# A change to a kernel

A Trainium2 kernel in Tile. Each change is traced through the code before it is run; then its result is given, and at the end why.

## The inputs

From the reference program:

~~~python
D_MODEL = 1024
BATCH = 1
SEQ = 2048
DEPTH = 1
GRID_W = 64
CTX_LEN = 256
N_FOURIER_GROUPS = 4
FOURIER_GROUP_DIM = 128
FOURIER_WIDTH = N_FOURIER_GROUPS * FOURIER_GROUP_DIM
NA_HEADS = 8
HEAD_DIM = 64
NA_WIDTH = NA_HEADS * HEAD_DIM
IN_WIDTH = FOURIER_WIDTH + 3 * NA_WIDTH
WIN_ROWS = 8
WIN_COLS = 16
N_BRANCHES = 2
D_FF = 4 * D_MODEL
ROPE_THETA = 10000.0
NORM_EPS = 1e-6
N_MOD = 6
kernel_name = "hybrid_fourier_natten_dit_block"
_drawn_inputs = setup_inputs
def setup_inputs(seed: int = 0) -> dict:
    key = jax.random.key(seed)
    ks = jax.random.split(key, 20)
    nrm = lambda k, shape, s: jax.random.normal(k, shape, jnp.float32) * s
    return {
        "x": nrm(ks[0], (BATCH, SEQ, D_MODEL), 1.0),
        "c": nrm(ks[1], (BATCH, D_MODEL), 1.0),
        "ctx": nrm(ks[2], (BATCH, CTX_LEN, D_MODEL), 1.0),
        "c_ctx": nrm(ks[3], (D_MODEL,), 1.0),
        "w_ada": nrm(ks[4], (DEPTH, D_MODEL, N_MOD * D_MODEL), D_MODEL ** -0.5),
        "b_ada": nrm(ks[5], (DEPTH, N_MOD * D_MODEL), 0.02),
        "norm1_g": 1.0 + nrm(ks[6], (DEPTH, D_MODEL), 0.02),
        "norm2_g": 1.0 + nrm(ks[7], (DEPTH, D_MODEL), 0.02),
        "w_in": nrm(ks[8], (DEPTH, D_MODEL, IN_WIDTH), D_MODEL ** -0.5),
        "q_norm_g": 1.0 + nrm(ks[9], (DEPTH, HEAD_DIM), 0.02),
        "k_norm_g": 1.0 + nrm(ks[10], (DEPTH, HEAD_DIM), 0.02),
        "rpb": nrm(ks[11], (DEPTH, NA_HEADS, 2 * WIN_ROWS - 1, 2 * WIN_COLS - 1), 0.1),
        "w_branch_gate": nrm(ks[12], (DEPTH, D_MODEL, N_BRANCHES * D_MODEL), D_MODEL ** -0.5),
        "w_fourier_out": nrm(ks[13], (DEPTH, FOURIER_WIDTH, D_MODEL), FOURIER_WIDTH ** -0.5),
        "w_attn_out": nrm(ks[14], (DEPTH, NA_WIDTH, D_MODEL), NA_WIDTH ** -0.5),
        "w_out": nrm(ks[15], (DEPTH, D_MODEL, D_MODEL), D_MODEL ** -0.5),
        "w_mlp1": nrm(ks[16], (DEPTH, D_MODEL, D_FF), D_MODEL ** -0.5),
        "w_mlp2": nrm(ks[17], (DEPTH, D_FF, D_MODEL), D_FF ** -0.5),
    }
def setup_inputs(seed=0):
    import zlib
    import numpy as np
    out = dict(_drawn_inputs(seed))
    spreads = {}
    factors = {'norm1_g': 8.0, 'norm2_g': 3.38, 'q_norm_g': 8.0, 'k_norm_g': 8.0, 'rpb': 8.0}
    for name, (base, spread) in spreads.items():
        noise = np.random.default_rng([zlib.crc32(name.encode()), seed]).standard_normal(out[name].shape)
        drawn = base * np.exp(spread * noise) if base else spread * noise
        out[name] = __import__('jax').numpy.asarray(drawn.astype(out[name].dtype))
    for name, factor in factors.items():
        out[name] = (out[name] * factor).astype(out[name].dtype)
    return out
~~~

## The kernel

This version passes the check below. Parts that the changes do not touch are left out, as marked.

~~~python
from contextlib import ExitStack, nullcontext
import concourse.bass as bass
import concourse.tile as tile
from concourse import mybir
from concourse.masks import make_identity
from concourse._compat import with_exitstack
# ... lines 7 to 12 stand in the diff
AX = mybir.AxisListType
PSUM = bass.MemoryType.PSUM
DRAM = bass.MemoryType.DRAM
D = 1024
S = 2048
C = 256
KT = D // 128
# ... lines 20 to 36 left out
def view(t, off, dims):
    return bass.AP(tensor=t.tensor, offset=t.offset + off, ap=[list(t.ap[0])] + [list(d) for d in dims])
# ... lines 39 to 41 left out
def dit_block(ctx: ExitStack, tc: tile.TileContext, a, out, taps=None, upto=9):
    nc = tc.nc
    act, dve, pool, pe, sp = nc.scalar, nc.vector, nc.gpsimd, nc.tensor, nc.sync
    def sbuf(name, side="left"):
        return tc.alloc_tile_pool(name=name, bufs=1, side=side, reuse_waits="tile")
    def psum(name, bufs, side="left"):
        return tc.alloc_tile_pool(name=name, bufs=bufs, side=side, space=PSUM, reuse_waits="tile")
    last_mm = [None]
    def mm3(ps, ops, start=True, stop=True):
        n = 3 * len(ops)
        i = 0
        for lh, ll, rh, rl in ops:
            for l, r in ((lh, rh), (lh, rl), (ll, rh)):
                last_mm[0] = pe.matmul(ps, l, r, start=(start and i == 0), stop=(stop and i == n - 1))
                i += 1
    def split_on(eng_lo, hi, lo, src, eng_hi=None):
        if eng_hi is None:
            act.activation(hi, src, AF.Copy)
# ... lines 60 to 63 left out
    def scratch(name, shape, dt=F32):
        return dp.tile(shape, dt, tag=name, name=name)
    fT = scratch("fT", [4, 128, S])
    gT = scratch("gT", [16, 128, S])
    qH = scratch("qH", [4, 128, S], F16)
    qL = scratch("qL", [4, 128, S], F16)
    kHL = scratch("kHL", [4, 2, 2, 64, S + C], F16)
    vF = scratch("vF", [18, 128, 512])
    v2 = scratch("v2", [4, 4, 64, 8, 256], F16)
    v2c = scratch("v2c", [2, 128, H * 128], F16)
    tT = [scratch(f"tT{c}", [16, 120, TCOL[c]]) for c in range(3)]
    yF = scratch("yF", [2, 2, 128, 1024])
    y64 = scratch("y64", [4, 1024])
    wfr = scratch("wfr", [4, 63, D])
# ... lines 78 to 84 stand in the diff
    make_identity(nc, ident)
    ones = cp.tile([128, 128], F32, tag="ones", name="ones")
# ... lines 87 to 92 stand in the diff
    ABc = cp.tile([128, 16], F32, tag="ABc", name="ABc")
    AB2 = cp.tile([128, 16], F32, tag="AB2", name="AB2")
    sil = cp.tile([128, 16], F32, tag="sil", name="sil")
    vecT = cp.tile([128, 80], F32, tag="vecT", name="vecT")
    g1r = cp.tile([128, D], F32, tag="g1r", name="g1r")
    g2r = cp.tile([128, D], F32, tag="g2r", name="g2r")
    vmax = cp.tile([128, 40], F32, tag="vmax", name="vmax")
    vsc = cp.tile([128, 4], F32, tag="vsc", name="vsc")
    qsc = cp.tile([128, 6], F32, tag="qsc", name="qsc")
    w1m = cp.tile([128, 16], F32, tag="w1m", name="w1m")
    w2m = cp.tile([128, 16], F32, tag="w2m", name="w2m")
    msc = cp.tile([128, 6], F32, tag="msc", name="msc")
    hsc = cp.tile([128, 4], F32, tag="hsc", name="hsc")
    col = cp.tile([128, 6], F32, tag="col", name="col")
# ... lines 107 to 109 left out
    def rstd_from(pool_, ss, n, inv, name, eps=EPS):
# ... lines 111 to 113 left out
        pool.tensor_tensor(rs, ms, mhalf[:, :n], op=ALU.pow)
        return rs
    pa = sbuf("p1a", "right")
    pb = sbuf("p1b")
    mmp = psum("p1mm", 4, "right")
    tpp = psum("p1tp", 2)
    adp = psum("p1ad", 1)
    xhs = []
    last_load, ordered = [None], [True]
    def load(dst, src):
        with tc.issue_after(last_load[0].ins) if ordered[0] and last_load[0] else nullcontext():
            last_load[0] = sp.dma_start(dst, src)
    def load_x(src, r0, name, xh=None, sq_on_dve=False, scale_on_dve=False):
        if xh is None:
            xh = pb.tile([128, D], F32, tag="xh", name=f"xh_{name}", bufs=5)
        load(xh, src[r0:r0 + 128, :])
        sq = pb.tile([128, D], F32, tag="xsq", name=f"xsq_{name}")
        ss = pb.tile([128, 1], F32, tag="ss", name=f"ss_{name}", bufs=4)
        if sq_on_dve:
            dve.tensor_tensor_reduce(out=sq, in0=xh, in1=xh, op0=ALU.mult, op1=ALU.add, scale=1.0, scalar=0.0, accum_out=ss)
        else:
            act.activation(sq, xh, AF.Square, accum_out=ss)
        rs = rstd_from(pb, ss, 1, 1.0 / D, name)
        if scale_on_dve:
            dve.tensor_scalar(out=xh, in0=xh, scalar1=rs, scalar2=None, op0=ALU.mult)
        else:
            act.activation(xh, xh, AF.Copy, scale=rs)
        return xh
    def hx_k(xhs, k, hx, ab, name, t_on_act=False):
        hH, hL = hx
        w = hH.shape[2]
        tp = tpp.tile([128, 512], F32, tag="tp", name=f"tp_{name}_{k}")[:, :w]
        for i, xh in enumerate(xhs):
            pe.transpose(tp[:, i * 128:(i + 1) * 128], xh[:, k * 128:(k + 1) * 128], ident)
        sc, bi = ab[:, 8 + k:9 + k], ab[:, k:k + 1]
        t = pb.tile([128, 512], F32, tag="ht", name=f"ht_{name}_{k}", bufs=2)[:, :w]
        act.activation(hH[:, k, :], tp, AF.Identity, bias=bi, scale=sc)
        if t_on_act:
            act.activation(t, tp, AF.Identity, bias=bi, scale=sc)
        else:
            dve.tensor_scalar(out=t, in0=tp, scalar1=sc, scalar2=bi, op0=ALU.mult, op1=ALU.add)
        dve.tensor_tensor(out=hL[:, k, :], in0=t, in1=hH[:, k, :].bitcast(F32), op=ALU.subtract)
    def build(hx, xhs, ab, name):
        w = hx.shape[3]
        for k in range(KT):
            tp = tpp.tile([128, 512], F32, tag="tp", name=f"tp_{name}_{k}")[:, :w]
            for i, xh in enumerate(xhs):
                pe.transpose(tp[:, i * 128:(i + 1) * 128], xh[:, k * 128:(k + 1) * 128], ident)
            sc, bi = ab[:, 8 + k:9 + k], ab[:, k:k + 1]
            t = pb.tile([128, 512], F32, tag="ht", name=f"ht_{name}_{k}", bufs=2)[:, :w]
            if k % 2:
                dve.tensor_scalar(out=t, in0=tp, scalar1=sc, scalar2=bi, op0=ALU.mult, op1=ALU.add)
            else:
                act.activation(t, tp, AF.Identity, bias=bi, scale=sc)
            act.activation(hx[:, 0, k], t, AF.Copy)
            dve.tensor_tensor(out=hx[:, 1, k], in0=t, in1=hx[:, 0, k], op=ALU.subtract)
        return hx
# ... lines 171 to 173 left out
    def norm_scale(ab, i, name):
        m = pb.tile([128, 6], F32, tag="hsm", name=f"hsm{name}")
        for o in range(2):
            dve.tensor_reduce(out=m[:, o:o + 1], in_=ab[:, 8 * o:8 * o + 8], axis=AX.X, op=ALU.max, apply_absolute_value=True)
        ps = adp.tile([128, 512], F32, tag="ad", name=f"phs{name}")
        pe.transpose(ps[0:2, :128], m[:, 0:2], ident)
        dve.tensor_reduce(out=m[0:2, 2:3], in_=ps[0:2, :128], axis=AX.X, op=ALU.max)
        dve.tensor_scalar(out=m[0:2, 3:5], in0=ident[0:2, 0:2], scalar1=m[0:2, 2:3], scalar2=None, op0=ALU.mult)
        ps = adp.tile([128, 512], F32, tag="ad", name=f"phb{name}")
        pe.matmul(ps[:, 0:2], ones[0:2, :], m[0:2, 3:5], start=True, stop=True)
        dve.tensor_copy(m[:, 0:2], ps[:, 0:2])
        p2 = hsc[:, 2 * i + 1:2 * i + 2]
        dve.scalar_tensor_tensor(out=p2, in0=m[:, 1:2], scalar=32.0, in1=m[:, 0:1], op0=ALU.mult, op1=ALU.add)
        power_of_two(p2, HTOP, 1.0e-6)
        dve.reciprocal(hsc[:, 2 * i:2 * i + 1], p2)
        dve.tensor_scalar(out=ab, in0=ab, scalar1=hsc[:, 2 * i:2 * i + 1], scalar2=None, op0=ALU.mult)
    def ada_load(c0, c1, name, wt=None):
        if wt is None:
            wt = pb.tile([128, KT, 256], F32, tag="awt", name=f"awt{name}", bufs=2)
        for i, c in enumerate((c0, c1)):
            load(wt[:, :, i * 128:(i + 1) * 128], w_ada[:, c:c + 128].rearrange("(k p) n -> p k n", p=128))
        return wt
    def ada_sum(wt, s0, name):
        acc = pb.tile([128, 2, 256], F32, tag="aacc", name=f"aacc{name}", bufs=2)
        for k in range(KT):
            o, sc = acc[:, k % 2, :], sil[:, s0 + k:s0 + k + 1]
            if k < 2:
                dve.tensor_scalar(out=o, in0=wt[:, k, :], scalar1=sc, scalar2=None, op0=ALU.mult)
            else:
                dve.scalar_tensor_tensor(out=o, in0=wt[:, k, :], scalar=sc, in1=o, op0=ALU.mult, op1=ALU.add)
        dve.tensor_tensor(out=acc[:, 0, :], in0=acc[:, 0, :], in1=acc[:, 1, :], op=ALU.add)
        return acc[:, 0, :]
    def ada_cols(dst, j, c0, gain, name, acc):
        ps = adp.tile([128, 512], F32, tag="ad", name=f"ad{name}")
        for i in range(2):
            pe.matmul(ps[:, i:i + 1], acc[:, i * 128:(i + 1) * 128], ones[:, 0:1], start=True, stop=True)
        b = 32 + c0 // 128
        dve.tensor_tensor(out=view(dst, j, [[8, 2]]), in0=ps[:, 0:2], in1=view(vecT, b, [[8, 2]]), op=ALU.add)
        dve.scalar_tensor_tensor(out=dst[:, 8 + j:9 + j], in0=dst[:, 8 + j:9 + j], scalar=1.0, in1=gain,
                                 op0=ALU.add, op1=ALU.mult)
    def side_work():
        for dst, d0, s0, g0, o in ((ABc, 0, 8, 16, "c"), (AB2, 3 * D, 0, 24, "m")):
            for k in range(KT):
                c0 = d0 + k * 128
                acc = ada_sum(ada_load(c0, c0 + D, f"{o}{k}"), s0, f"{o}{k}")
                yield
                ada_cols(dst, k, c0, vecT[:, g0 + k:g0 + k + 1], f"{o}{k}", acc)
                yield
            if o == "c":
                norm_scale(ABc, 1, "c")
                yield
        for g, c0 in ((g1r, 2 * D), (g2r, 5 * D)):
            for c in range(0, D, 256):
                acc = ada_sum(ada_load(c0 + c, c0 + c + 128, f"g{c0 + c}"), 0, f"g{c0 + c}")
                yield
                br = pb.tile([120, 16, 32], F32, tag="wm", name=f"br{c0 + c}")[0:1, 0:8, :].rearrange("p a b -> p (a b)")
                sp.dma_start(br, b_ada[:, c0 + c:c0 + c + 256])
                dve.tensor_tensor(out=acc[0:1, :], in0=acc[0:1, :], in1=br, op=ALU.add)
                ps = adp.tile([128, 512], F32, tag="ad", name=f"adg{c0 + c}")
                pe.matmul(ps[:, :256], ones, acc, start=True, stop=True)
                act.activation(g[:, c:c + 256], ps[:, :256], AF.Copy)
                yield
        sp.dma_start(wfr, raw(a["w_fourier_out"][0], 127 * D, [[128 * D, 4], [-D, 63], [1, D]]))
        r = pb.tile([120, 128], F32, tag="rp", name="rp")
# ... lines 238 to 240 left out
        for ct in range(3):
            w, off = TCOL[ct], 16 * TOFF[ct]
            t = pb.tile([120, 16, 32], F32, tag="wm", name=f"wm{ct}")[:, :, :w]
            sp.dma_start(t, a["wmask"][:, off:off + 16 * w].rearrange("o (c k) -> o c k", c=16).broadcast_to([120, 16, w]))
            pool.tensor_tensor(t, t, view(r, 63 + (0, -8, -8)[ct], [[-1, 16], [1, w]]), op=ALU.subtract)
            sp.dma_start(tT[ct].rearrange("c d k -> d c k"), t)
            yield
        for i in range(32):
            wt = pb.tile([128, KT, 256], F32, tag="awt", name=f"w12m{i}", bufs=2).rearrange("p k n -> p (k n)")
            j = i % 16
            if i < 16:
                sp.dma_start(wt, a["w_mlp1"][0, j // 2 * 128:(j // 2 + 1) * 128, j % 2 * 2048:(j % 2 + 1) * 2048])
# ... lines 253 to 259 stand in the diff
            dve.tensor_reduce(out=m[:, i:i + 1], in_=src, axis=AX.X, op=ALU.max, apply_absolute_value=True)
        ps = adp.tile([128, 512], F32, tag="ad", name="pms")
        pe.transpose(ps[0:4, :128], m[:, 0:4], ident)
        dve.tensor_reduce(out=m[0:4, 4:5], in_=ps[0:4, :128], axis=AX.X, op=ALU.max)
        dve.tensor_scalar(out=m[0:4, 5:9], in0=ident[0:4, 0:4], scalar1=m[0:4, 4:5], scalar2=None, op0=ALU.mult)
# ... lines 265 to 270 stand in the diff
        for i, top in enumerate((BTOP, BTOP, WTOP, ATOP)):
            dve.tensor_scalar(out=m[:, i:i + 1], in0=m[:, i:i + 1], scalar1=1.0e-12, scalar2=2.0 / top, op0=ALU.max, op1=ALU.mult)
        dve.tensor_scalar(out=m[:, 0:4].bitcast(I32), in0=m[:, 0:4].bitcast(I32), scalar1=0x7F800000, scalar2=None, op0=ALU.bitwise_and)
        dve.reciprocal(msc[:, 0:4], m[:, 0:4])
        dve.tensor_tensor(out=m[:, 4:5], in0=m[:, 0:1], in1=m[:, 1:2], op=ALU.mult)
        dve.tensor_tensor(out=msc[:, 3:4], in0=msc[:, 3:4], in1=m[:, 4:5], op=ALU.mult)
        dve.tensor_tensor(out=msc[:, 4:5], in0=m[:, 3:4], in1=m[:, 3:4], op=ALU.mult)
# ... lines 278 to 282 left out
    def tick():
        with tc.issue_after(last_load[0].ins):
            for o in beside:
                next(o, None)
    def load_raw(w, c0, name):
        wt = pa.tile([128, KT, 256], F32, tag="wst", name=f"ws_{name}", bufs=2)
        for g in range(2):
# ... lines 290 to 306 stand in the diff
            dve.tensor_tensor(out=u[:, 1 + i:2 + i], in0=p2, in1=hsc[:, 2 * i + 1:2 * i + 2], op=ALU.mult)
            if name[0] in "qk":
# ... lines 309 to 315 stand in the diff
            act.activation(r[:, 0, ks], wt[:, ks], AF.Copy, scale=u[:, 0:1])
# ... lines 317 to 325 stand in the diff
        w, u = wu
        for m in range(2):
            ps = mmp.tile([128, 512], F32, tag="mm", name=f"ps_{name}_{m}")
            ms = slice(m * 128, (m + 1) * 128)
# ... lines 330 to 335 stand in the diff
            g = pb.tile([128, 64], F32, tag=f"gain{qk}", name=f"gain{qk}")
            sp.dma_start(g, a[f"{qk}_norm_g"].broadcast_to([128, 64]))
            gain[qk] = g
        dve.tensor_scalar(out=gain["q"], in0=gain["q"], scalar1=-0.125, scalar2=None, op0=ALU.mult)
        for i, qk in enumerate("qk"):
            p2 = qsc[:, i:i + 1]
            dve.tensor_reduce(out=p2, in_=gain[qk], axis=AX.X, op=ALU.max, apply_absolute_value=True)
            dve.tensor_scalar(out=p2, in0=p2, scalar1=1.0e-6, scalar2=1.0 / QTOP, op0=ALU.max, op1=ALU.mult)
            dve.tensor_scalar(out=p2.bitcast(I32), in0=p2.bitcast(I32), scalar1=0x7F800000, scalar2=None, op0=ALU.bitwise_and)
            dve.reciprocal(qsc[:, 2 + i:3 + i], p2)
            dve.tensor_scalar(out=gain[qk], in0=gain[qk], scalar1=qsc[:, 2 + i:3 + i], scalar2=None, op0=ALU.mult)
        for i in range(2):
            dve.tensor_tensor(out=qsc[:, 4 + i:5 + i], in0=qsc[:, 2 * i:2 * i + 1], in1=qsc[:, 2 * i + 1:2 * i + 2], op=ALU.mult)
    def load_rope():
        for nm in ("cos", "sin"):
            both = pb.tile([128, 2, 16, 64], F32, tag="r" + nm, name=f"r{nm}")
            for i, qk in enumerate("qk"):
                r = both[:, i]
# ... lines 354 to 365 stand in the diff
            mm3(ps, [(h[:, 0, k, cs], h[:, 1, k, cs], w[:, 0, k], w[:, 1, k]) for k in range(KT)])
            sq = pb.tile([128, 256], F32, tag="sq", name=f"sq_{nm}", bufs=2)
            act.activation(sq, ps, AF.Square)
            ss = pb.tile([128, 4], F32, tag="ss4", name=f"ss_{nm}", bufs=2)
            dve.tensor_reduce(out=ss, in_=sq.rearrange("p (h d) -> p h d", d=64), axis=AX.X, op=ALU.add)
            rs = rstd_from(pb, ss, 4, 1.0 / 64, nm, eps)
# ... lines 372 to 382 stand in the diff
                for o in (0, 16):
                    dve.tensor_tensor(out=view(qr, o, [[32, 8], [1, 16]]), in0=view(t1, o, [[32, 8], [1, 16]]),
# ... lines 385 to 393 stand in the diff
                    dst = [view(t_, p * 512 + 2 * i * 16, [[16, 2], [128, 4], [1, 16]]) for t_ in (sH, sL)]
                    act.activation(dst[0], src, AF.Copy)
                    dve.tensor_tensor(out=dst[1], in0=src, in1=dst[0], op=ALU.subtract)
            else:
# ... lines 398 to 412 stand in the diff
        for i in range(h.shape[3] // 128):
            nm = f"{name}_{i}"
# ... lines 415 to 426 stand in the diff
    sp.dma_start(vec[16:24, :], a["norm1_g"].rearrange("o (k p) -> (o k) p", p=128))
    sp.dma_start(vec[24:32, :], a["norm2_g"].rearrange("o (k p) -> (o k) p", p=128))
    sp.dma_start(vec[32:80, :], b_ada.rearrange("o (k p) -> (o k) p", p=128))
    def hx_room(name):
        return pa.tile([128, 2, KT, 512], F16, tag="hx", name=name, bufs=4)
    spare = [hx_room(f"spare{i}").bitcast(F32).rearrange("p o k t -> p (o k t)") for i in range(2)]
    spare = [t[:, o:o + 2048] for t in spare for o in (0, 2048)]
    spare.append(pb.tile([128, 2, KT, C], F16, tag="hc", name="sparec").bitcast(F32).rearrange("p o k t -> p (o k t)"))
    spare.append(pb.tile([128, 2, 16, 64], F32, tag="rcos", name="sparer").rearrange("p o t d -> p (o t d)"))
    def first_load(k):
        room = spare[k].rearrange("p (k n) -> p k n", n=256) if k < 6 else None
        return ada_load(k * 128, D + k * 128, f"s{k}", room)
    first_ada = {0: first_load(0)}
    xhs = [load_x(x2, i * 128, f"00{i}", sq_on_dve=i == 3) for i in range(4)]
    ps = adp.tile([128, 512], F32, tag="ad", name="pvec")
    pe.transpose(ps[:, :80], vec, ident[:80, :80])
    dve.tensor_copy(vecT, ps[:, :80])
    e = pb.tile([128, 16], F32, tag="e", name="e")
# ... lines 445 to 450 left out
    f_, q_, k_, v_ = [[(p, w_in, i * 512 + u * 256, u) for u in range(2)] for i, p in enumerate("fqkv")]
    g_ = [("g", w_g, u * 256, u) for u in range(8)]
    seq = [f_, g_[4:6], (q_[0], g_[0]), (q_[1], g_[1]), v_, (k_[0], g_[2]), (k_[1], g_[3]), g_[6:8]]
    def load_pair_unit(n, u):
        kind, w, c0, i = seq[n][u]
        return load_unit(w, c0, f"{kind}{i}")
    def pair(n):
        return [loaded.pop(f"{kind}{i}") for kind, _, _, i in seq[n]]
    hx32 = [hx_room(f"first{o}").bitcast(F32R).rearrange("p o k t -> p (o k t)").rearrange("p (k t) -> p k t", t=512) for o in "HL"]
    first = [mmp.tile([128, 512], F32, tag="mm", name=f"ps_first{m}") for m in range(4)]
    sums = []
    def first_sums(k):
        if k not in first_ada:
            first_ada[k] = first_load(k)
        sums.append(ada_sum(first_ada[k], 0, f"s{k}"))
# ... lines 466 to 471 left out
    raw_f = [pa.tile([128, KT, 256], F32, tag="wst", name=f"ws_f{u}", bufs=2) for u in range(2)]
    w_first = {}
    def first_half(g):
        for u in range(2):
            wt = raw_f[u][:, 4 * g:4 * g + 4]
            load(wt, w_in[g * 512:(g + 1) * 512, u * 256:(u + 1) * 256].rearrange("(k p) n -> p k n", p=128))
            if (g, u) == (1, 1):
                r = pb.tile([128, 2, 16, 64], F32, tag="rsin", name="w_first11").bitcast(F32R).rearrange("p o t d -> p (o t d)")
                r = r.rearrange("p (o k n) -> p o k n", o=2, n=256)
            else:
                r = pa.tile([128, 2, 4, 256], F32R, tag="w", name=f"w_first{g}{u}", bufs=4)
            w_first[g, u] = r
            split_on(dve, r[:, 0], r[:, 1], wt)
    first_half(0)
    first_channels(0)
    for k in range(KT):
# ... lines 488 to 491 left out
        for m in range(4):
            w, ms = w_first[k // 4, m // 2], slice((m % 2) * 128, (m % 2 + 1) * 128)
            mm3(first[m], [(w[:, 0, k % 4, ms], w[:, 1, k % 4, ms], hx32[0][:, k, :], hx32[1][:, k, :])], k == 0, k == KT - 1)
    room = hx_room("x1").bitcast(F32).rearrange("p o k t -> p (o k t)")
    xh = [load_x(x2, (4 + i) * 128, f"01{i}", room[:, i * D:(i + 1) * D], i >= 2, True) for i in range(4)]
    ordered[0] = False
    norm_scale(AB, 0, "x")
    for u in range(2):
        for _ in load_unit(w_in, u * 256, f"f{u}", raw_f[u]):
            pass
    hx = {1: build(hx_room("hx1"), xh, AB, "1")}
    for m in range(4):
        put_T(first[m], fT, m, 0, AF.Copy, f"first{m}")
    def first_tokens():
        r = hx_room("hx0")
        for k in range(0, KT, 2):
            ks = slice(k, k + 2)
            h = [t[:, ks].bitcast(F32) for t in hx32]
            s = hsc[:, 0:1]
            act.activation(r[:, 0, ks], h[0], AF.Copy, scale=s)
            o = pb.tile([128, D], F32, tag="xsq", name=f"o0_{k}").rearrange("p (k t) -> p k t", k=2)
            dve.scalar_tensor_tensor(out=o, in0=h[0], scalar=s, in1=r[:, 0, ks], op0=ALU.mult, op1=ALU.subtract)
# ... lines 514 to 544 stand in the diff
        x_load.append(sp.dma_start(X, fT[g]))
        n = 511
        xa, xb = X[:, 1:512], view(X, 2047, [[-1, n]])
        xc, xd = view(X, 1023, [[-1, n]]), X[:, 1025:1536]
        fo = fb.tile([128, 4, 512], F32, tag="fold", name=f"fold{g}", bufs=2)
        spc = fb.tile([128, 4], F32, tag="spc", name=f"spc{g}", bufs=4)
        for o, op in ((0, ALU.add), (1, ALU.subtract)):
# ... lines 552 to 557 left out
        dve.tensor_tensor(out=fo[:, 0, 0:1], in0=X[:, 0:1], in1=X[:, 1024:1025], op=ALU.add)
        dve.tensor_tensor(out=fo[:, 2, 0:1], in0=X[:, 0:1], in1=X[:, 1024:1025], op=ALU.subtract)
        dve.memset(fo[:, 1, 0:1], 0.0)
        dve.tensor_tensor(out=fo[:, 3, 0:1], in0=X[:, 512:513], in1=X[:, 1536:1537], op=ALU.subtract)
        dve.tensor_tensor(out=spc[:, 0:1], in0=X[:, 512:513], in1=X[:, 1536:1537], op=ALU.add)
        dve.tensor_reduce(out=spc[:, 2:4], in_=fo[:, 0, :].rearrange("p (t e) -> p e t", e=2), axis=AX.X, op=ALU.add)
        dve.scalar_tensor_tensor(out=spc[:, 1:2], in0=spc[:, 2:3], scalar=spc[:, 3:4], in1=spc[:, 0:1], op0=ALU.subtract, op1=ALU.add)
        folds[g] = (fo, spc)
    def split_values():
        dve.tensor_reduce(out=vsc[:, 0:1], in_=vmax[:, :36], axis=AX.X, op=ALU.max)
        ps = adp.tile([128, 512], F32, tag="ad", name="pvm")
        pe.transpose(ps[0:1, :128], vsc[:, 0:1], ident)
        dve.tensor_reduce(out=vsc[0:1, 1:2], in_=ps[0:1, :128], axis=AX.X, op=ALU.max)
        ps = adp.tile([128, 512], F32, tag="ad", name="pvb")
        pe.matmul(ps[:, 0:1], ones[0:1, :], vsc[0:1, 1:2], start=True, stop=True)
# ... lines 573 to 575 left out
        for t in range(18):
            if t % 2 == 0:
                w_ = pb.tile([128, 4, 512], F32, tag="awt", name=f"vi{t}", bufs=2)
            vi = w_[:, 2 * (t % 2), :].rearrange("p (h d) -> p h d", d=64)
            vh = w_[:, 2 * (t % 2) + 1, :].bitcast(F16).rearrange("p (h o d) -> p h o d", o=2, d=64)
            sp.dma_start(vi, vF[t].rearrange("p (h d) -> p h d", d=64))
            act.activation(vh[:, :, 0, :], vi, AF.Copy, scale=vsc[:, 3:4])
# ... lines 583 to 589 left out
            yield
    def fourier_prep():
        fold(0)
        yield
        for i in range(4):
            tH, tL = (fb.tile([128, 4, 512], F32R, tag=f"t{o}{i}", name=f"t{o}{i}") for o in "HL")
            tabs.append((tH, tL))
            tw = pa.tile([128, 4, 512], F32, tag="wst", name=f"tw{i}", bufs=2)
            sp.dma_start(tw, a["seq"][i].rearrange("(j p) m -> p j m", p=128))
            for j in range(4):
                split_on((pool, dve)[j % 2], tH[:, j], tL[:, j], tw[:, j])
                yield
        fold(1)
    for n in range(len(seq)):
        if n == 1:
            with tc.issue_after(last_load[0].ins):
                load_gains()
                load_rope()
        if n == 3:
            xh_c = [load_x(a["ctx"][0], i * 128, f"c{i}") for i in range(2)]
            hx["c"] = build(pb.tile([128, 2, KT, C], F16, tag="hc", name="hc"), xh_c, ABc, "c")
        if n == len(seq) - 1:
# ... lines 612 to 617 stand in the diff
            fb = sbuf("ffb")
            chp = psum("ffch", 3)
            smp = psum("ffsm", 1)
            chan = fb.tile([128, 392], F32, tag="chan", name="chan")
            sp.dma_start(chan, a["chan"])
            beside = [fourier_prep()]
        run_pair(n)
        if seq[n][0][0] == "v":
            beside.append(split_values())
    for _ in beside[0]:
        pass
    pa.release()
    mmp.release()
    sqp = psum("ffsq", 4, "right")
    p0 = sbuf("at0", "right")
# ... lines 633 to 637 left out
    E = [fa.tile([128, 2, 4, 4], F32R, tag="e" + o, name="e" + o) for o in "HL"]
    Gs, spcs = {}, []
    def channel_dft(g):
        fo, spc = folds.pop(g)
        p, h = divmod(g, 2)
        if h == 0:
            Gs[p] = [tuple(fa.tile([128, 4, 128], F32R, tag=f"g{o}{i}", name=f"g{o}{p}_{i}", bufs=2) for o in "HL")
                     for i in range(4)]
        spcs.append(spc)
# ... lines 647 to 666 left out
    def seq_part(G, i, name):
        ps = sqp.tile([128, 512], F32, tag="sq", name=f"psq{name}")[:G[0].shape[2]]
# ... lines 669 to 671 left out
    def add_alternating(o, ps, c):
        dve.scalar_tensor_tensor(out=o.rearrange("p (n a) -> p n a", a=2), in0=view(alt[:o.shape[0]], 0, [[0, 256], [1, 2]]),
# ... lines 674 to 677 left out
    def seq_dft(p):
        room = fb.tile([128, S], F32, tag="X", name="A1") if p else None
        for i in range(4):
# ... lines 681 to 684 left out
            else:
                act.activation(o, ps, AF.Copy)
            act.dma_start(yF[p, i % 2, :, (i // 2) * 512:(i // 2 + 1) * 512], o)
    def seq_dft64():
        for i in (0, 2):
# ... lines 690 to 693 left out
            else:
                act.activation(o, ps, AF.Copy)
# ... lines 696 to 706 left out
    def fetch(dst, src):
        with tc.issue_after(in_order[0].ins):
            in_order[0] = sp.dma_start(dst, src)
    tables = []
    for rt in range(3):
        nr = TROW[rt]
        tables.append(p1.tile([128, 2, nr * 80 + 2 * C], F32, tag=f"bt{rt}", name=f"bt{rt}"))
# ... lines 714 to 716 left out
    def load_k(hp, h2):
        t = p0.tile([128, S + C], F16, tag="k", name=f"k{hp}_{h2}", bufs=4)
        fetch(t, kHL[hp, h2].rearrange("o p t -> (o p) t"))
        return t
    def load_ctx_v(hp):
        vc = p0.tile([128, 2, 256], F16, tag="vc", name=f"vc{hp}", bufs=2)
        fetch(vc, v2c[:, :, hp * 256:(hp + 1) * 256].rearrange("t p c -> p t c"))
        return vc
    def load_q(hp, rb):
        rs = slice(rb * 512, (rb + 1) * 512)
# ... lines 727 to 779 left out
    for _ in load_bias(0, 0, fetch):
        pass
    for _ in first_heads:
        pass
    biases.append(load_bias(0, 1))
    for _ in range(4):
# ... lines 786 to 796 left out
    p2 = sbuf("at2", "right")
# ... lines 798 to 804 left out
    def merge_fourier():
        wf = a["w_fourier_out"][0]
        def stage(name, n=128):
            return mf.tile([128, D], F32, tag="st", name=name, bufs=4)[:n]
        def pairs(tag, n=2):
            return [mf.tile([128, n, D], F32R, tag=tag + o, name=tag + o) for o in "HL"]
# ... lines 811 to 853 left out
        cs = []
        for p in range(2):
            cs.append([mf.tile([128, 1], F32R, tag=f"c{o}{p}", name=f"c{o}{p}") for o in "HL"])
# ... lines 857 to 866 left out
        ps = mmp.tile([128, 512], F32, tag="mm", name="puc")
# ... lines 868 to 904 left out
        return tc.issue_after(tail[eng].ins) if eng in tail else nullcontext()
    def block(hp, rb, cb, h2, yp):
        K, vc, vt, bt = keys[hp][h2], ctxv[hp], vts[hp][cb], tables[RTYPE[rb]][:, h2]
        nm = f"{2 * hp + h2}_{rb}_{cb}"
# ... lines 909 to 911 left out
        cs = slice(cb * 128, (cb + 1) * 128)
# ... lines 913 to 937 left out
        tp = tpp.tile([128, 1024], F32, tag="tp", name=f"tp{nm}")
# ... lines 939 to 998 left out
    def load_rows_of(pool_, src, hi, lo, n, name):
        for k in range(n):
            wt = pool_.tile([128, D], F32, tag="wst", name=f"{name}{k}", bufs=2)
# ... lines 1002 to 1022 left out
        for _ in range(n_fill if last_qk[0] else 0):
# ... lines 1024 to 1030 left out
    for _ in range(3):
# ... lines 1032 to 1036 left out
    for _ in filler:
# ... lines 1038 to 1048 left out
    def load_x1():
        r0 = next(x1r, None)
        if r0 is not None:
            x1s.append(pg.tile([128, D], F32, tag="x1", name=f"x1_{r0}", bufs=3))
            sp.dma_start(x1s[-1], x2[r0:r0 + 128, :])
    def out_proj(t, i):
        mH, mL = merged[t]
        r0 = t * W + i * 128
        nm = f"{t}_{i}"
        cs = slice(i * 128, (i + 1) * 128)
# ... lines 1059 to 1068 left out
        act.activation(xh, x1, AF.Square, accum_out=ss)
        rs = rstd_from(pg, ss, 1, 1.0 / D, "b" + nm)
        act.activation(xh, x1, AF.Copy, scale=rs)
        normed[t, i] = xh
    def norm_T(t, q_=sp):
        tm = pg.tile([128, KT, 2, 128], F32, tag="tm", name=f"tm{t}")
        x0, x1 = (normed.pop((t, i)) for i in range(2))
        for q in range(4):
            tp = tpp.tile([128, 2, 2, 128], F32, tag="tp", name=f"tpb{t}_{q}")
# ... lines 1078 to 1099 left out
        t1 = total(4, b12, b11)
        t2 = total(5, b22, t1)
# ... lines 1102 to 1116 left out
    for k in range(8):
        next(attn)
        wt = stage_wo(k)
        dve.tensor_tensor(out=wt, in0=wt, in1=g1r, op=ALU.mult)
        split_on((pool, dve)[k % 2], wo[0][:, k, :], wo[1][:, k, :], wt)
    for _ in attn:
# ... lines 1123 to 1128 left out
        for _ in attn_out(t + 2, mmp, pg):
# ... lines 1130 to 1142 left out
    def load_w1(half, f, p_):
        nm = f"{half}_{f}"
        wt = pl.tile([128, KT, 256], F32, tag="w1r", name=f"w1r{nm}", bufs=2)
# ... lines 1146 to 1166 left out
        act.activation(hi, src, AF.Copy, scale=scale)
        dve.scalar_tensor_tensor(out=lo, in0=src, scalar=scale, in1=hi, op0=ALU.mult, op1=ALU.subtract)
    def product(c, wc, hc, nm):
        ps = mmp.tile([128, 512], F32, tag="mm", name=f"pm{nm}_{c}")
# ... lines 1171 to 1178 left out
        nm = f"{half}_{f}"
# ... lines 1180 to 1186 left out
            hi, lo = r[i, j] = [pr.tile([128, 512], F16, tag=f"a{p}{f // 2 % 2}{i}{j}", name=f"a{p}{nm}_{i}{j}") for p in "HL"]
# ... lines 1188 to 1224 left out
    def load_w2(f):
        w = [pr.tile([128, D], F16, tag="w2" + o, name=f"w2{o}{f}", bufs=8) for o in "HL"]
        wt = pr.tile([128, D], F32, tag="w2s", name=f"w2s{f}", bufs=3)
# ... lines 1228 to 1230 left out
    def mlp2(ps, half, f, i, n, start, stop):
        (aH, aL), (wH, wL) = hid[half, f // 2 * 2][f % 2, i % 2], w2s[half * NF + f]
        cs, ns = slice(i // 2 * 128, (i // 2 + 1) * 128), slice(n * 512, (n + 1) * 512)
# ... lines 1234 to 1238 left out
    for half in range(S // T):
# ... lines 1240 to 1257 left out
                    pss[i_, n_] = p2p.tile([128, 512], F32, tag="p2", name=f"p2{half}_{f}_{i_}_{n_}")
# ... lines 1259 to 1283 left out
def shape_constants():
# ... lines 1285 to 1299 left out
    cs, z = np.cos(ch), np.zeros((128, 64))
# ... lines 1301 to 1308 left out
    seq = np.stack([np.cos(te), np.sin(te), np.cos(to), so])
# ... lines 1310 to 1328 left out
~~~

## The check

Each version is built for the chip and then run in the instruction-level simulator with its race detector on. The run must end, and the outputs must be finite and agree with the reference within bounds. A version can fail by a data race, a semaphore race, a deadlock, NaN or inf, wrong values, a read of memory that it has not written, or a refusal by the build. The simulator fills memory that was never written with NaN and refuses most reads of bytes that still belong to an earlier tile. Tile gives a tile its slot at its first write; tiles of one tag take their slots in the order in which the code first writes them, while other ready work may be reordered; a deadlock over slots is found when the kernel is built. The race detector takes semaphore waits and drains, with what follows from them, as order. Queue order serves between TensorE's matmuls and transposes, except in the row-tile case below; on another engine it does not order a compute instruction's write after an earlier compute instruction's read, whatever the distance. It also counts as data races, when nothing orders them, two engines on one PSUM bank and 32-partition quadrant, reads included; two matmuls from different row tiles of one tiling mode into one bank and quadrant; and two Pool instructions in which different Q7 cores both read or both write the same 16 partitions, the cores being counted from each operand's start partition. A wait on an engine's compute instruction covers its earlier compute instructions. Most reads of SBUF or PSUM bytes last written under another tensor's name are refused, padding included.

## Change 1, to the kernel above

~~~diff
--- before.py
+++ after.py
@@ -7,6 +7,7 @@
 F32 = mybir.dt.float32
 F32R = mybir.dt.float32r
 F16 = mybir.dt.float16
+BF16 = mybir.dt.bfloat16
 I32 = mybir.dt.int32
 AF = mybir.ActivationFunctionType
 ALU = mybir.AluOpType
@@ -78,7 +79,6 @@
     mF = scratch("mF", [8, 128, S])
     yA = scratch("yA", [4, 128, S])
     x1d = scratch("x1d", [S, D])
-    umd = scratch("umd", [16, 128])
     hcd = scratch("hcd", [2, 7, 128, 4, 1024], F16)
     cp = ctx.enter_context(tc.tile_pool(name="const", bufs=1))
     ident = cp.tile([128, 128], F32, tag="ident", name="ident")
@@ -87,6 +87,8 @@
     pool.memset(ones, 1.0)
     mhalf = cp.tile([128, 8], F32, tag="mhalf", name="mhalf")
     pool.memset(mhalf, -0.5)
+    half = cp.tile([128, 2], F32, tag="half", name="half")
+    pool.memset(half, 0.5)
     mone = cp.tile([128, 1], F32, tag="mone", name="mone")
     pool.memset(mone, -1.0)
     AB = cp.tile([128, 16], F32, tag="AB", name="AB")
@@ -253,7 +255,7 @@
             else:
                 sp.dma_start(wt.rearrange("p (k n) -> p k n", k=2),
                              a["w_mlp2"][0, j * 256:(j + 1) * 256, :].rearrange("(k p) n -> p k n", p=128))
-            dve.tensor_reduce(out=(w1m, w2m)[i // 16][:, j:j + 1], in_=wt, axis=AX.X, op=ALU.max, apply_absolute_value=True)
+            act.activation(wt, wt, AF.Square, accum_out=(w1m, w2m)[i // 16][:, j:j + 1])
             yield
         m = pb.tile([128, 10], F32, tag="msd", name="msd")
         for i, src in enumerate((w1m, AB2[:, 8:16], w2m, AB2[:, 0:8])):
@@ -265,6 +267,7 @@
         ps = adp.tile([128, 512], F32, tag="ad", name="pmb")
         pe.matmul(ps[:, 0:4], ones[0:4, :], m[0:4, 5:9], start=True, stop=True)
         dve.tensor_copy(m[:, 0:4], ps[:, 0:4])
+        pool.tensor_tensor(view(m, 0, [[2, 2]]), view(m, 0, [[2, 2]]), half, op=ALU.pow)
         dve.tensor_tensor(out=m[:, 4:5], in0=m[:, 1:2], in1=m[:, 3:4], op=ALU.add)
         dve.scalar_tensor_tensor(out=m[:, 1:2], in0=m[:, 1:2], scalar=32.0, in1=m[:, 3:4], op0=ALU.mult, op1=ALU.add)
         dve.scalar_tensor_tensor(out=m[:, 3:4], in0=m[:, 4:5], scalar=1024.0, in1=m[:, 0:1], op0=ALU.mult, op1=ALU.mult)
@@ -290,17 +293,19 @@
             load(wt[:, 4 * g:4 * g + 4], w[g * 512:(g + 1) * 512, c0:c0 + 256].rearrange("(k p) n -> p k n", p=128))
         return wt
     def load_unit(w, c0, name, wt=None):
-        n = units.setdefault(name, len(units))
         if wt is None:
             wt = load_raw(w, c0, name)
             yield
         u = pa.tile([128, 6], F32, tag="usc", name=f"usc_{name}", bufs=4)
-        dve.tensor_reduce(out=u[:, 5:6], in_=wt.rearrange("p k n -> p (k n)"), axis=AX.X, op=ALU.max, apply_absolute_value=True)
-        pool.dma_start(umd[n].rearrange("(p o) -> p o", o=1), u[:, 5:6])
-        um = pa.tile([128, 128], F32, tag="um", name=f"um_{name}", bufs=2)
-        pool.dma_start(um, umd[n:n + 1].broadcast_to([128, 128]))
+        sq = pb.tile([128, D], F32, tag="xsq", name=f"usq_{name}").bitcast(BF16)
+        act.activation(sq, wt.rearrange("p k n -> p (k n)"), AF.Square, accum_out=u[:, 5:6])
+        pool.tensor_tensor(u[:, 5:6], u[:, 5:6], half[:, 0:1], op=ALU.pow)
+        yield
         p2 = u[:, 5:6]
-        dve.tensor_reduce(out=p2, in_=um, axis=AX.X, op=ALU.max)
+        ps = adp.tile([128, 512], F32, tag="ad", name=f"pu_{name}")
+        with tc.issue_after(last_mm[0].ins):
+            pe.matmul(ps[:, 0:1], ones, p2, start=True, stop=True)
+        dve.tensor_copy(p2, ps[:, 0:1])
         power_of_two(p2, HTOP, 1.0e-9)
         dve.reciprocal(u[:, 0:1], p2)
         for i in range(2 if name[0] in "kv" else 1):
@@ -309,7 +314,6 @@
                 e = u[:, 3 + i:4 + i]
                 dve.tensor_tensor(out=e, in0=u[:, 0:1], in1=hsc[:, 2 * i:2 * i + 1], op=ALU.mult)
                 dve.scalar_tensor_tensor(out=e, in0=e, scalar=EPS, in1=e, op0=ALU.mult, op1=ALU.mult)
-        yield
         r = pa.tile([128, 2, KT, 256], F16, tag="w", name=f"w_{name}", bufs=4)
         for g in range(2):
             ks = slice(4 * g, 4 * g + 4)
@@ -317,9 +321,9 @@
             dve.scalar_tensor_tensor(out=r[:, 1, ks], in0=wt[:, ks], scalar=u[:, 0:1], in1=r[:, 0, ks],
                                      op0=ALU.mult, op1=ALU.subtract)
         loaded[name] = r, u
-    units, loaded = {}, {}
+    loaded = {}
     def put_T(ps, dst, m, tk, func, name, scale=1.0):
-        o = pa.tile([128, 512], F32, tag="ot", name=f"ot_{name}", bufs=3)
+        o = pa.tile([128, 512], F32, tag="ot", name=f"ot_{name}", bufs=2)
         act.activation(o, ps, func, scale=scale)
         sp.dma_start(dst[m, :, tk:tk + 512], o)
     def unit_T(wu, h, dst, m0, tk, func, name):
@@ -330,6 +334,7 @@
             mm3(ps, [(w[:, 0, k, ms], w[:, 1, k, ms], h[:, 0, k], h[:, 1, k]) for k in range(KT)])
             put_T(ps, dst, m0 + m, tk, func, f"{name}_{m}", u[:, 1:2])
             tick()
+            yield
     rope, gain = {}, {}
     def load_gains():
         for qk in "qk":
@@ -354,12 +359,13 @@
                 sp.dma_start(r, a[nm].rearrange("(t p) d -> p t d", p=128))
                 pool.tensor_tensor(r, r, gain[qk].unsqueeze(1).broadcast_to([128, 16, 64]), op=ALU.mult)
                 rope[nm, qk] = r
+    turned = []
     def unit_qk(wu, h, qk, p0, tk, t_rope, name):
         w, u = wu
         nt = h.shape[3] // 128
         eps = u[:, 3:4] if t_rope is not None else u[:, 4:5]
-        sH, sL = (pb.tile([128, 2, 512], F16, tag="s" + o, name=f"s{o}_{name}") for o in "HL")
-        for i in range(nt):
+        st = {}
+        def front(i):
             nm = f"{name}_{i}"
             cs = slice(i * 128, (i + 1) * 128)
             ps = mmp.tile([128, 512], F32, tag="mm", name=f"ps_{nm}")[:, :256]
@@ -372,11 +378,11 @@
             qn = pb.tile([128, 4, 64], F32, tag="qn", name=f"qn_{nm}", bufs=2)
             dve.tensor_tensor(out=qn, in0=ps.rearrange("p (h d) -> p h d", d=64),
                               in1=rs.unsqueeze(2).broadcast_to([128, 4, 64]), op=ALU.mult)
-            qr = pb.tile([128, 4, 64], F32, tag="qr", name=f"qr_{nm}", bufs=2)
+            qr = pb.tile([128, 4, 64], F32, tag="qr", name=f"qr_{nm}", bufs=4)
             if t_rope is not None:
                 tt = t_rope + i
-                t1 = pb.tile([128, 4, 64], F32, tag="t1", name=f"t1_{nm}", bufs=2)
-                t2 = pb.tile([128, 4, 64], F32, tag="t2", name=f"t2_{nm}", bufs=2)
+                t1 = pb.tile([128, 4, 64], F32, tag="t1", name=f"t1_{nm}")
+                t2 = pb.tile([128, 4, 64], F32, tag="t2", name=f"t2_{nm}")
                 cg, sg = rope["cos", qk], rope["sin", qk]
                 dve.tensor_tensor(out=t1, in0=qn, in1=cg[:, tt:tt + 1, :].broadcast_to([128, 4, 64]), op=ALU.mult)
                 dve.tensor_tensor(out=t2, in0=qn, in1=sg[:, tt:tt + 1, :].broadcast_to([128, 4, 64]), op=ALU.mult)
@@ -385,9 +391,17 @@
                                       in1=view(t2, 16 - o, [[32, 8], [1, 16]]), op=ALU.add)
             else:
                 dve.tensor_tensor(out=qr, in0=qn, in1=gain[qk].unsqueeze(1).broadcast_to([128, 4, 64]), op=ALU.mult)
+            return qr
+        def back(i, qr):
+            nm = f"{name}_{i}"
+            cs = slice(i * 128, (i + 1) * 128)
+            if i == 0:
+                st["s"] = [pb.tile([128, 2, 512], F16, tag="s" + o, name=f"s{o}_{name}", bufs=2) for o in "HL"]
+            sH, sL = st["s"]
             tp = tpp.tile([128, 512], F32, tag="tp", name=f"tq_{nm}")[:, :256]
-            for p in range(2):
-                pe.transpose(tp[:, p * 128:(p + 1) * 128], qr[:, 2 * p:2 * p + 2, :].rearrange("p h d -> p (h d)"), ident)
+            with tc.issue_after(last_mm[0].ins):
+                for p in range(2):
+                    pe.transpose(tp[:, p * 128:(p + 1) * 128], qr[:, 2 * p:2 * p + 2, :].rearrange("p h d -> p (h d)"), ident)
             if qk == "q":
                 for p in range(2):
                     src = tp[:, p * 128:(p + 1) * 128].rearrange("p (r b c) -> p r b c", r=2, b=4)
@@ -398,15 +412,25 @@
                 tp3 = tp.rearrange("p (a t) -> p a t", a=2)
                 act.activation(sH[:, :, cs], tp3, AF.Copy)
                 dve.tensor_tensor(out=sL[:, :, cs], in0=tp3, in1=sH[:, :, cs], op=ALU.subtract)
+            if i < nt - 1:
+                return
+            wd = nt * 128
+            for o, s_ in enumerate((sH, sL)):
+                if qk == "q":
+                    sp.dma_start((qH, qL)[o][p0:p0 + 2, :, tk:tk + wd].rearrange("a p t -> p a t"), s_)
+                    continue
+                for h in range(2):
+                    sp.dma_start(kHL[p0:p0 + 2, h, o ^ h, :, tk:tk + wd].rearrange("a p t -> p a t"),
+                                 s_[64 * h:64 * h + 64, :, :wd])
+        for i in range(nt):
+            turned.append((back, i, front(i)))
+            turn(2)
             tick()
-        wd = nt * 128
-        for o, s_ in enumerate((sH, sL)):
-            if qk == "q":
-                sp.dma_start((qH, qL)[o][p0:p0 + 2, :, tk:tk + wd].rearrange("a p t -> p a t"), s_)
-                continue
-            for h in range(2):
-                sp.dma_start(kHL[p0:p0 + 2, h, o ^ h, :, tk:tk + wd].rearrange("a p t -> p a t"),
-                             s_[64 * h:64 * h + 64, :, :wd])
+            yield
+    def turn(left):
+        while len(turned) > left:
+            f, i, qr = turned.pop(0)
+            f(i, qr)
     def unit_v(wu, h, u, tt, name):
         w, sc = wu
         und = sc[:, 1:2] if tt < 16 else sc[:, 2:3]
@@ -415,12 +439,13 @@
             cs = slice(i * 128, (i + 1) * 128)
             ps = mmp.tile([128, 512], F32, tag="mm", name=f"ps_{nm}")[:, :256]
             mm3(ps, [(h[:, 0, k, cs], h[:, 1, k, cs], w[:, 0, k], w[:, 1, k]) for k in range(KT)])
-            vo = pb.tile([128, 256], F32, tag="vo", name=f"vo_{nm}", bufs=3)
+            vo = pb.tile([128, 256], F32, tag="vo", name=f"vo_{nm}", bufs=2)
             act.activation(vo, ps, AF.Copy, scale=und)
             j = 2 * (tt + i) + u
             dve.tensor_reduce(out=vmax[:, j:j + 1], in_=vo, axis=AX.X, op=ALU.max, apply_absolute_value=True)
             sp.dma_start(vF[tt + i, :, u * 256:(u + 1) * 256], vo)
             tick()
+            yield
     vec = pb.tile([80, 128], F32, tag="vec", name="vec")
     sp.dma_start(vec[0:8, :], a["c"].rearrange("o (k p) -> (o k) p", p=128))
     sp.dma_start(vec[8:16, :], a["c_ctx"].rearrange("(k p) -> k p", p=128))
@@ -514,31 +539,42 @@
             dve.scalar_tensor_tensor(out=r[:, 1, ks], in0=h[1], scalar=s, in1=o, op0=ALU.mult, op1=ALU.add)
         return r
     def run_pair(n):
-        wu, new = pair(n), {}
+        wu, new = pair(n), [load_pair_unit(n + 1, u) for u in range(2)] if n + 1 < len(seq) else []
         js = [0, 1, "c", 2, 3] if n else [1, 2, 3]
         for j in js:
             tk = S if j == "c" else j * 512
+            parts = []
             for u, (kind, _, _, i) in enumerate(seq[n]):
                 if j == "c" and kind not in "kv":
                     continue
                 nm = f"{kind}{i}{j}"
                 if kind == "f":
-                    unit_T(wu[u], hx[j], fT, 2 * i, tk, AF.Copy, nm)
+                    parts.append(unit_T(wu[u], hx[j], fT, 2 * i, tk, AF.Copy, nm))
                 elif kind == "g":
-                    unit_T(wu[u], hx[j], gT, 2 * i, tk, AF.Sigmoid, nm)
+                    parts.append(unit_T(wu[u], hx[j], gT, 2 * i, tk, AF.Sigmoid, nm))
                 elif kind in "qk":
-                    unit_qk(wu[u], hx[j], kind, 2 * i, tk, None if j == "c" else 4 * j, nm)
+                    parts.append(unit_qk(wu[u], hx[j], kind, 2 * i, tk, None if j == "c" else 4 * j, nm))
                 else:
-                    unit_v(wu[u], hx[j], i, tk // 128, nm)
-                if j != "c" and j > 0 and n + 1 < len(seq):
-                    if j == 1:
-                        new[u] = load_pair_unit(n + 1, u)
-                    next(new[u], None)
+                    parts.append(unit_v(wu[u], hx[j], i, tk // 128, nm))
+            mixed = seq[n][0][0] in "qk"
+            for u, part in enumerate(parts):
+                if mixed:
+                    for i, _ in enumerate(part):
+                        if i % 2 and len(parts) > 1:
+                            next(parts[1], None)
+                    if u == 0:
+                        turn(2)
+                else:
+                    for _ in part:
+                        turn(0)
                 if n == 0 and u == 0 and j < 3:
                     if j == 1:
                         hx[0] = first_tokens()
                     xh = [load_x(x2, ((j + 1) * 4 + i) * 128, f"{j + 1}{i}", None, i >= 2, i >= 2) for i in range(4)]
                     hx[j + 1] = build(hx_room(f"hx{j + 1}"), xh, AB, f"{j + 1}")
+            for _ in range((0, 1, 2)[j] if n == 0 and j in (1, 2) else j in (0, 1, 2)):
+                for o in new:
+                    next(o, None)
     folds, tabs, x_load = {}, [], []
     def fold(g, eng=pool):
         X = fb.tile([128, S], F32, tag="X", name=f"X{g}")
@@ -612,6 +648,7 @@
             for o in beside:
                 for _ in o:
                     pass
+            turn(0)
             adp.release()
             tpp.release()
             pb.release()
~~~

### Trace

1. The diff, in order.
- `BF16` name added; DRAM scratch `umd` removed.
- Constant `half` [128,2] = 0.5, written by Pool.
- `side_work`: the DVE abs-max of the MLP weight tiles becomes an ACT Square with `accum_out` into `w1m`/`w2m`; one Pool pow is added on columns 0 and 2 of `m`.
- `load_unit`: abs-max and DRAM round trip (`umd`, `um`) become Square into a `xsq` tile, Pool pow, and a ones matmul into `ad`; the second yield moves.
- `put_T`: `ot` 3 to 2 slots. `unit_T`, `unit_v`: a yield per step; `vo` 3 to 2.
- `unit_qk`: split into `front` and a delayed `back` through `turned`; `qr` 2 to 4 slots, `t1`/`t2` 2 to 1, `sH`/`sL` 1 to 2.
- `run_pair`: generators interleaved, loads advanced at other trips; `turn(0)` added before `adp`, `tpp` and `pb` go.

2. `half`: written by `pool.memset(half, 0.5)` before any use. The function later has `for half in range(S // T)`, which rebinds the name. Could a closure read an integer? The readers are `side_work` and `load_unit`. `side_work` is drained by `for o in beside: for _ in o: pass` at n = 7, and the last `load_unit` ends in run_pair(6). Both precede the rebinding, so the name is still the tile.

3. MLP bound. `act.activation(wt, wt, AF.Square, accum_out=...[:, j:j + 1])` covers 2048 fp32 per partition, in place at equal indices. Nothing later needs `wt`; the next `awt` tile is loaded anew. All 16 columns of each of `w1m`, `w2m` are written for i = 0..31 before the reduce over them. The maximum of the sums of squares is carried to all partitions, then `view(m, 0, [[2, 2]])` names columns 0 and 2, which the tuple `(w1m, AB2[:, 8:16], w2m, AB2[:, 0:8])` makes the two weight bounds. Columns 1 and 3 stay plain. Operands are SBUF fp32 [128,2]; Pool already runs `pow` in `rstd_from`. Each partition belongs to one core in every operand, starting at partition 0.

4. Is the new bound safe? A row's L2 norm is at least its largest element, so nothing overflows. For `w_mlp1`, about sqrt(2048)/32 = 1.4 against a maximum near 0.15: nine times looser. The hi/lo F16 pair loses absolute resolution only near 2^-24, and scaled values shrink by about 2^3. The constants BTOP, WTOP and ATOP are left out, but tops in F16's upper range leave ample room.

5. `load_unit` bound. `sq` is a [128,1024] F32 tile, bitcast to BF16 [128,2048]; `wt.rearrange("p k n -> p (k n)")` is [128,2048]. Shapes match. Is the accumulation low precision? `accum_out` is a column of `u`, F32, and the Trainium skill (ScalarE activation tables) says the accumulator adds the fp32 results, so the bf16 output does not enter the sum. `sq` is never read, so no stale bytes arise from it.

6. The sum: `pe.matmul(ps[:, 0:1], ones, p2)` adds 128 norms, about 128 × 1.41 = 181, on every partition alike, since each output row sees identical ones. The bound is about 1200 times the true maximum, or ten bits. An F16 hi/lo split has about 22 significant bits while lo stays normal. With a top near 2^15 a typical weight 0.03 becomes about 5.4 and lo's absolute spacing 2^-24 is a relative 1e-8. Even with a top of 1024 the weight is 0.17 and the error some 2e-7. The inverse scale comes from the same `p2`, and the eps columns use `u[:, 0:1]`, so the q/k norm is consistent. Values remain correct.

7. Order around `p2`: ACT writes it, Pool raises it, PE reads it, `dve.tensor_copy(p2, ps[:, 0:1])` overwrites it. Each is a tracked dependency on tile `u`. `last_mm[0]` is set before the first call, because the `first[m]` loop runs `mm3` before `load_unit(w_in, ...)`.

8. Count of `next` calls. A new-unit generator needs three: load, Square and pow, rest. For n = 0, js = [1,2,3]: j = 1 gives 1, j = 2 gives `(0, 1, 2)[2]` = 2, j = 3 gives `range(False)` = 0; total 3. For n ≥ 1: j = 0, 1, 2 one each, "c" and 3 none; total 3. `loaded` therefore holds both units when `pair(n + 1)` pops. `(0,1,2)[j]` is evaluated only for integer j. At n = 7 `new` is empty, so no `adp` use follows its release.

9. Slots, taking code order as the schedule to test for deadlock. `wst`: pair n+1's raw tiles are first written at the end of j = 0 of pair n (j = 1 for n = 0), after pair n's splits. `w` (4): pair n's two and pair n+1's two at j = 2; f0 and f1 follow the three `w_first` tiles and need one slot back, freed by the `first[m]` products before. `usc` (4): two and two; `back` does not read `u`. `ad` (1): every tile is written and drained in one step with no yield between. `xsq` (1): one writer at a time. `ot` and `vo` are finished before their yield.

10. Delayed part. `turned` holds 2 before a `front`; `qr` then makes 3 live, and `turn(2)` ends the oldest. 3 ≤ 4. `t1`, `t2` live only inside `front`. `back` runs first in, first out, so `s` of a unit is filled for i = 0..nt−1 before its DMA at `i == nt - 1`; the next unit's `s` starts after. For "c", nt = 2, only `:wd` = 256 columns are read, all written. Every edge of `issue_after(last_mm[0].ins)` points to an earlier instruction, so code order satisfies all constraints and no cycle forms.

11. Closures: `back` binds its own `h`, while `front` reads the unit's `h`; `st` and `nt` are per call. `turn` is defined before any generator runs.

12. Mixed loop, (q0,g0): q yields i = 0..3, g is advanced at 1 and 3 (both m), and the u = 1 loop ends it. For "c" with k, `parts` has length 1 and `len(parts) > 1` guards it; with q or g alone it is empty. `hx["c"]` is read only for k and v, n ≥ 4, and built at n = 3. `hsc` of the context is ready: it needs 17 side steps, and tick counts per unit are unchanged.

13. Flush: two `back`s left from n = 3 run in n = 4 at the first `turn(0)`; two left from n = 6 run at the new `turn(0)` before `adp.release()`. Their DRAM stores precede the attention loads.

14. Space: `pa` loses 1 KiB (`um`) and 2 KiB (`ot`); `pb` gains 2 (`qr`) + 4 (`s`) − 2 (`t1`,`t2`) − 1 (`vo`) = 3 KiB; the constants gain 32 B. Net nearly zero; the total cannot be formed. PSUM pools are unchanged.

15. Weighing: no fault was found. The riskiest access is the delayed `back` reading `qr` and `tpp` after its unit, closed by `qr` `bufs=4` and by `turn(0)` before the releases. Residual doubt lies in the unseen scale constants and the 32 B. The forecast is that the version passes.

Verdict before the run: it passes the check (chance of passing: 85 in 100).

### Result

The version passed the check.

## Why change 1 passed

A near version produced NaN or inf:

~~~text
NonfiniteError: kHL_61 has 65536 nan elements, 22.22222222222222%
~~~

From that version to this one:

~~~diff
--- before.py
+++ after.py
@@ -567,5 +567,5 @@
                 else:
                     for _ in part:
-                        pass
+                        turn(0)
                 if n == 0 and u == 0 and j < 3:
                     if j == 1:
@@ -649,4 +649,5 @@
                 for _ in o:
                     pass
+            turn(0)
             adp.release()
             tpp.release()
~~~

The place most easily broken is the delayed `back`. `turned.append((back, i, front(i)))` followed by `turn(2)` leaves up to two entries queued, and two at the end of every such pair, and a unit's stores are issued only in its last `back`, past `if i < nt - 1: return`.

After pair 6 the two entries left are i = 2 and i = 3 of `k1` at j = 3. Pair 7 holds only g units. The added `turn(0)` before `adp.release()` runs these two while `tpp` and `pb` still exist, so `kHL[2:4, ..., 1536:2048]` is written.

The near version had neither `turn(0)`, so that last `back` never ran. Each `load_k` reads `kHL[hp, h2]`, 128 × 2304 = 294912 elements. The missing 512 columns are 128 × 512 = 65536 of them, or 22.22 %, exactly the message's figures. The message does not name the reader; `load_k` for `hp` 2 or 3 is likely.

The `turn(0)` in the unmixed loop flushes the q tail during pair 4. Without it that tail would still be emptied by `turn(2)` in pair 5, and in pair 7 the same loop would reach the k tail only after `tpp` and `pb` are released. So by the code the flush before the release is the one that writes the k tail in time; either alone was not run. The rule comes from the code and the checker's NaN fill of unwritten memory.

On a chip. No chip run of this version is shown, and a pass in the simulator leaves that open.

The trace in hindsight. The forecast was right. Step 13 decided it: it followed the two entries left from pair 6 to the flush before the release. Step 10 supplied the count of two and the store at `i == nt - 1`.

Step 6 is false in "lo's absolute spacing 2^-24 is a relative 1e-8". At 5.4, hi has spacing 2^-8, so lo reaches 2^-9, where its spacing is 2^-20, about 1.8e-7 relative. The conclusion that the split stays accurate stands.

Steps 4 and 6 rested on the unprinted BTOP, WTOP, ATOP and HTOP, and step 14 could not form a total. The pass settles those doubts for the simulator and the build.

To carry over. When a change defers work through a queue that keeps a fixed number of entries, count the entries left after the last producer, and find the flush that runs them before their pools are released and before their stores are read.
